# A change to a kernel

A Trainium2 kernel in raw Bass. Each change is traced through the code before it is run; then its result is given, and at the end why.

## The inputs

From the reference program:

~~~python
D_MODEL = 1024
BATCH = 1
SEQ = 256
DEPTH = 2
DEC_BATCH = 8
DEC_SEQ = 1
PAST_LEN = 256
PAGE_SIZE = 128
F32 = jnp.float32
EPS = 1e-6
POOL_WIDTH = D_MODEL // 4
POOL_GROUPS = 4
POOL_GROUP_WIDTH = POOL_WIDTH // POOL_GROUPS
POOL_WINDOWS = (2, 4, 8, 16)
POOL_PREV = max(POOL_WINDOWS) - 1
DIFF_HEADS = 4
DIFF_HEAD_DIM = D_MODEL // 16
DIFF_V_DIM = 2 * DIFF_HEAD_DIM
QK_WIDTH = DIFF_HEADS * 2 * DIFF_HEAD_DIM
ATTN_WIDTH = DIFF_HEADS * DIFF_V_DIM
Q_BLOCK = 128
SSM_WIDTH = D_MODEL // 4
SSM_GROUP_CH = 16
SSM_GROUPS = SSM_WIDTH // SSM_GROUP_CH
SSM_STATE = 64
DT_MIN = 0.001
DT_MAX = 0.1
IN_WIDTH = POOL_WIDTH + 2 * QK_WIDTH + ATTN_WIDTH + SSM_WIDTH
MIX_WIDTH = POOL_WIDTH + ATTN_WIDTH + SSM_WIDTH
NUM_BUCKETS = 32
MAX_EXACT = NUM_BUCKETS // 2
MAX_DISTANCE = 128
N_EXPERTS = 64
TOP_K = 8
N_EXPERT_GROUPS = 8
TOPK_GROUPS = 4
D_EXPERT = D_MODEL // 4
D_SHARED = D_EXPERT
ROUTED_SCALE = 2.5
kernel_name = 'hybrid_pool_diffattn_s5_moe_step'
~~~

The reference program's inputs, by name, type and shape:

~~~text
x_prompt: float32 [1, 256, 1024]
x_sample: float32 [8, 1, 1024]
cache_k: float32 [21, 2, 128, 4, 128]
cache_v: float32 [21, 2, 128, 4, 128]
state_pool: float32 [8, 2, 15, 256]
state_ssm_re: float32 [8, 2, 16, 64]
state_ssm_im: float32 [8, 2, 16, 64]
page_table: int32 [8, 2]
c_prompt: float32 [1, 1024]
c_sample: float32 [8, 1024]
rel_bias: float32 [32, 4]
w_ada: float32 [2, 1024, 6144]
b_ada: float32 [2, 6144]
norm1_g: float32 [2, 1024]
norm2_g: float32 [2, 1024]
final_g: float32 [1024]
w_in: float32 [2, 1024, 2048]
w_out: float32 [2, 1024, 1024]
pool_w: float32 [2, 4, 64, 64]
pool_scale: float32 [2, 256]
lam_q1: float32 [2, 64]
lam_k1: float32 [2, 64]
lam_q2: float32 [2, 64]
lam_k2: float32 [2, 64]
subln_g: float32 [2, 128]
ssm_a_re: float32 [2, 16, 64]
ssm_a_im: float32 [2, 16, 64]
ssm_log_dt: float32 [2, 16]
ssm_b_re: float32 [2, 16, 64, 16]
ssm_b_im: float32 [2, 16, 64, 16]
ssm_c_re: float32 [2, 16, 16, 64]
ssm_c_im: float32 [2, 16, 16, 64]
ssm_d: float32 [2, 256]
glu_w: float32 [2, 256, 256]
glu_b: float32 [2, 256]
router_w: float32 [2, 1024, 64]
router_bias: float32 [2, 64]
exp_w_gate: float32 [2, 64, 1024, 256]
exp_w_up: float32 [2, 64, 1024, 256]
exp_w_down: float32 [2, 64, 256, 1024]
shared_w_gate: float32 [2, 1024, 256]
shared_w_up: float32 [2, 1024, 256]
shared_w_down: float32 [2, 256, 1024]
~~~

## The kernel

This version passes the check below. Parts that the changes do not touch are left out, as marked.

~~~python
import math
import numpy as np
import concourse.bass as bass
from concourse import mybir
F32 = mybir.dt.float32
I32 = mybir.dt.int32
F32R = mybir.dt.float32r
ACT = mybir.ActivationFunctionType
ALU = mybir.AluOpType
AX = mybir.AxisListType
P = 128
D = 1024
KD = D // P
DEPTH = 2
NP_ = 256
NS = 8
T = NP_ + NS
NC = 1 + NS
EPS = 1e-6
POOL_W, HEADS, HD, VD = 256, 4, 64, 128
WINDOWS = (2, 4, 8, 16)
PREV = 15
ATT_W = HEADS * VD
IN_W = 2048
C_POOL, C_Q, C_K, C_V, C_U = 0, 2, 6, 10, 14
PROJ = IN_W // P
SG, SN, SCH = 16, 64, 16
SC = SG * SN // P
PAST, PAGE = 256, 128
PAGES = PAST // PAGE
ROWS = NS * HEADS * 2
NE, TOPK, NG, TOPG = 64, 8, 8, 4
PG = NE // NG
DE = 256
SCALE_R = 2.5
SEG = 2048
ADA_SEGS, IN_SEGS, OUT_SEGS = 6 * D // 256, IN_W // 256, D // 256
WIDE_ADA, WIDE_IN = ADA_SEGS // 2, IN_SEGS // 2
WIDE_OUT = WIDE_ADA + WIDE_IN
WIDE_SHARED = WIDE_OUT + 1
WIDE_EXP = WIDE_SHARED + 1
WIDE_FILLS = WIDE_EXP + NE
NARROW_SHARED = OUT_SEGS - 1
NARROW_EXP = NARROW_SHARED + 1
NARROW_FILLS = NARROW_EXP + NE
assert WIDE_FILLS % 2 == 0 and NARROW_FILLS % 2 == 0 and WIDE_EXP % 2 == 0 and NARROW_EXP % 2 == 0
NEG = -1e30
ROUND = 12582912.0
TWO_PI_A = 6.28125
TWO_PI_B = 2 * math.pi - 6.28125
R_BADA, R_N1, R_N2, R_PS, R_SD, R_GB, R_SUB, R_AR, R_AI = 0, 48, 56, 64, 66, 68, 70, 71, 79
R_ALL = R_AI + SC
BUCKET_COLS = NP_ + P + 1
K_ID = 0
K_INV = K_ID + P
K_T = K_INV + 2 * NP_
K_HALF = K_T + NP_
K_LOW = K_HALF + 2
K_CMB = K_LOW + NG * NG
K_M0 = K_CMB + NS * HEADS
K_M1 = K_M0 + 1
K_AB = K_M1 + 1
K_BKT = K_AB + NS
K_LAM = K_BKT + PAST + 1
K_ONE = K_LAM + 2 * DEPTH
K_END = K_ONE + P
# ... lines 67 to 94 left out
class Signal:
    def __init__(self, sem, per_layer):
        self.sem, self.per_layer = sem, per_layer
    def by(self, layer, k):
        return layer * self.per_layer + k
class Links:
    def __init__(self, eng, sem, per_layer):
        self.eng, self.sem, self.per_layer = eng, sem, per_layer
        self.before, self.made, self.layer = 0, 0, None
    def enter(self, layer):
        self.before, self.made, self.layer = self.made, 0, layer
    def check(self):
        assert self.made == self.per_layer, (self.made, self.per_layer)
    def leave(self):
        self.made, self.layer = self.before + DEPTH * self.per_layer, None
    def __call__(self, ins):
        self.made += 1
        ins.then_inc(self.sem, 1)
        at = self.made if self.layer is None else self.layer * self.per_layer + self.before + self.made
        self.eng.wait_ge(self.sem, at)
def program(nc, a, out):
    ctx_list = []
    def keep(cm):
        ctx_list.append(cm)
        return cm.__enter__()
    places = {}
    def sb(name, shape, dt=F32):
        places[name] = -(-nc.sbuf_base // 32) * 32
        return keep(nc.sbuf_tensor(name, shape, dt))
    def rounded(name, of, first, shape):
        return nc.alloc_sbuf_tensor_at(name, shape, F32R, offset=places[of] + 4 * first)
    def sem(name):
        return keep(nc.semaphore(name))
    def sig(name, per_layer):
        return Signal(sem(name), per_layer)
# ... lines 130 to 133 left out
    mixT = sb("mixT", [P, KD, T])
# ... lines 135 to 137 left out
    vbuf = sb("vbuf", [P, 4, PAGES, 512])
    cosT = sb("cosT", [P, SC, NP_])
    sinT = sb("sinT", [P, SC, NP_])
    oT = sb("oT", [P, HEADS, T])
# ... lines 142 to 144 left out
    scratch = sb("scratch", [P, 4224])
    prow = sb("prow", [R_ALL, P])
    hrow = sb("hrow", [P, P])
# ... lines 148 to 158 left out
    poolw = sb("poolw", [P, 2, P])
    prevrow = sb("prevrow", [NS * PREV, POOL_W])
# ... lines 161 to 177 left out
    sm = sb("sm", [P, 64])
    sp_ = sb("sp_", [P, 24, SC])
    i0 = sb("i0", [P, 2, SC, NS])
# ... lines 181 to 193 left out
    ps = keep(nc.psum_tensor("ps", [P, 8, 512], F32))
    skew = nc.dram_tensor("skew", (HEADS * P * BUCKET_COLS,), F32, kind="Internal").ap()
    ident = cst[:, K_ID:K_ID + P]
    ones = cst[:, K_ONE:K_ONE + P]
# ... lines 198 to 200 left out
    modrow = scratch[0:NC, 0:1024].rearrange("p (a b) -> p a b", a=2)
    ang = scratch[:, 1024:1024 + 4 * 512].rearrange("p (a j t) -> p a j t", a=4, j=2)
    prod = scratch[:, 0:1024].rearrange("p (g n) -> p g n", g=PAGES)
    od = scratch[0:NS * HEADS, 1024:1536]
    sbuf_s = scratch[:, 0:1024].rearrange("p (n m k) -> p n m k", n=2, m=2)
    sbuf_p = scratch[:, 1024:2048].rearrange("p (n m k) -> p n m k", n=2, m=2)
    sbuf_w = scratch[:, 2048:2560].rearrange("p (n k) -> p n k", n=2)
    sbuf_w0 = scratch[:, 2560:2816]
    sbuf_wT = scratch[:, 2816:3840].rearrange("p (n k q) -> p n k q", n=2, k=2)
    osq = scratch[:, 0:HEADS * T].rearrange("p (h t) -> p h t", h=HEADS)
    osd = scratch[:, HEADS * T:2 * HEADS * T].rearrange("p (h t) -> p h t", h=HEADS)
    rot = scratch[:, 0:3072].rearrange("p (a j t) -> p a j t", a=6, j=2)
    hs = scratch[:, 3072:3072 + 4 * T].rearrange("p (r j t) -> p r j t", r=2, j=2)
    yv = scratch[:, 0:2 * T].rearrange("p (a t) -> p a t", a=2)
    zv = scratch[:, 2 * T:4 * T].rearrange("p (a t) -> p a t", a=2)
    gv = scratch[:, 4 * T:6 * T].rearrange("p (a t) -> p a t", a=2)
    bb = scratch[:, 3072:3328].rearrange("p (r k c) -> p r k c", r=2, k=SC)
    crow2 = scratch[:, 3328:3840].rearrange("p (r t n) -> p r t n", r=2, t=2)
    pe64 = scratch[0:ROWS, 1536:1536 + PAST + 1]
    selb = oT[0:NS, :, :].rearrange("p a b -> p (a b)")[:, 0:NS * P].rearrange("p (b q) -> p b q", b=NS)
# ... lines 221 to 224 left out
    pooled = mixT[:, 0:2, :]
# ... lines 226 to 240 left out
    def plain(t):
        return t.bitcast(F32)
# ... lines 243 to 259 left out
    N_PARAM = 33
    params_loaded = sig("params_loaded", 16 * N_PARAM)
    rows_turned = sig("rows_turned", 1)
# ... lines 263 to 311 left out
    w_turned = sig("w_turned", 2 * HEADS)
    w_copied = sig("w_copied", 2 * HEADS)
    pv_made = sig("pv_made", HEADS)
    pv_copied = sig("pv_copied", HEADS)
    o_ready = sig("o_ready", 1)
    o_squared = sig("o_squared", 1)
    o_sums = sig("o_sums", 1)
    o_var = sig("o_var", 1)
    o_sd = sig("o_sd", 1)
    attn_mixed = sig("attn_mixed", 1)
    pool_sample = sig("pool_sample", 1)
    pool_prompt = sig("pool_prompt", 1)
    pool_made = sig("pool_made", 2)
    pool_mixed = sig("pool_mixed", 2)
    bu_made = sig("bu_made", SC // 2)
    bu_used = sig("bu_used", SC // 2)
    hs_ready = sig("hs_ready", SC // 2)
    y_made = sig("y_made", SC // 2)
    y_ready = sig("y_ready", 1)
# ... lines 331 to 359 left out
    N_STORE = 4 + 1 + 3 + NS + 2 + 2 * NS
# ... lines 361 to 363 left out
    def unit_wide(layer, e0, j):
        k = WIDE_SHARED + 1 + j
        return wide_loaded[k % 2], 32 * (layer * (WIDE_FILLS // 2) + k // 2 + 1) + 16 * e0
    def unit_narrow(layer, e0, j):
        k = NARROW_SHARED + 1 + j
        return narrow_loaded[k % 2], 16 * (layer * (NARROW_FILLS // 2) + k // 2 + 1) + 8 * e0
    block = keep(nc.Block())
    def wide_at(layer, f):
        return wide_loaded[f % 2], 32 * (layer * (WIDE_FILLS // 2) + f // 2 + 1)
    def narrow_at(layer, f):
        return narrow_loaded[f % 2], 16 * (layer * (NARROW_FILLS // 2) + f // 2 + 1)
    @block.sync
    def _(sp):
        def columns(w, s):
            return w[:, 256 * s:256 * s + 256].rearrange("(k p) n -> p k n", p=P)
        def seg(t):
            return t.rearrange("p (k n) -> p k n", k=KD)
# ... lines 381 to 396 left out
            def gate_up(g, u, f, slot):
                sp.wait_ge(wide_free, layer * WIDE_FILLS + f + 1)
                for j, w in enumerate((g, u)):
                    sp.dma_start(seg(wide[:, slot, j]), w.rearrange("(k p) n -> p k n", p=P)).then_inc(wide_loaded[slot], 16)
            def down(d, f, slot):
                sp.wait_ge(narrow_free, layer * NARROW_FILLS + f + 1)
                sp.dma_start(narrow[:, slot].rearrange("p (k n) -> p k n", k=2),
                             d.rearrange("(k p) n -> p k n", p=P)).then_inc(narrow_loaded[slot], 16)
# ... lines 405 to 420 left out
    def _(pool):
        gp = nc.gpsimd
        def load(sem_, dst, src):
            pool.dma_start(dst, src, allow_slow_non_contiguous=True).then_inc(sem_, 16)
        load(start_loaded, cst[:, :], a["consts"])
        for t in range(2):
# ... lines 427 to 432 left out
        chain = Links(pool, plink, 9)
        def held():
            ticks[0] += 1
            gp.tensor_tensor(tick_p[:, ticks[0] - 1:ticks[0]], cst[0:1, K_ONE:K_ONE + 1], cst[0:1, K_ONE:K_ONE + 1], ALU.add)
# ... lines 437 to 440 left out
        before = chain.made
# ... lines 442 to 456 left out
        with pool.Fori(0, DEPTH) as layer:
            chain.enter(layer)
            pool.wait_ge(params_free, layer + 1)
            n0 = [0]
            def par(dst, src):
                n0[0] += 1
                load(params_loaded.sem, dst, src)
            def rows(v):
                return v.rearrange("(k p) -> k p", p=P)
# ... lines 466 to 495 left out
            def load_k(b):
                for g in range(PAGES):
                    load(k_loaded[b % 2].sem, kbuf[:, b % 2, g, :], kcf[pages[b * PAGES + g] * DEPTH + layer])
            def load_v(b):
                for g in range(PAGES):
                    load(v_loaded[b % 4].sem, vbuf[:, b % 4, g, :], vcf[pages[b * PAGES + g] * DEPTH + layer])
            pool.wait_ge(x_ready.sem, x_ready.by(layer, 1))
            held()
            for b in range(2):
# ... lines 505 to 507 left out
            for b in range(2, NS):
                pool.wait_ge(dec_products.sem, dec_products.by(layer, b - 1))
                held()
                load_k(b)
            def store(dst, src):
                st[0] += 1
                pool.dma_start(dst, src, allow_slow_non_contiguous=True).then_inc(stores, 16)
            st = [0]
            pool.wait_ge(prows_copied.sem, prows_copied.by(layer, 1))
            held()
            for n, name in enumerate(("k_prompt", "v_prompt")):
# ... lines 519 to 521 left out
            store(out["pool_prompt"][0, layer], poolrow[:, :])
            pool.wait_ge(srows_copied.sem, srows_copied.by(layer, 1))
            held()
            store(out["k_sample"].rearrange("b l s h d -> l b (s h d)")[layer], rowsS[:, 512:1024])
            store(out["v_sample"].rearrange("b l s h d -> l b (s h d)")[layer], rowsS[:, 1024:1536])
            ps_o = out["pool_sample"].rearrange("b l t c -> l b t c")
            store(ps_o[layer, :, PREV - 1, :], rowsS[:, 1536:1792])
            pool.wait_ge(params_loaded.sem, params_loaded.by(layer, 16 * N_PARAM))
            held()
            for b in range(NS):
                store(ps_o[layer, b, 0:PREV - 1, :], prevrow[PREV * b + 1:PREV * b + PREV, :])
            pool.wait_ge(proj_made.sem, proj_made.by(layer, PROJ))
            pool.wait_ge(proj_copied_a.sem, proj_copied_a.by(layer, 1))
            pool.wait_ge(proj_copied_v.sem, proj_copied_v.by(layer, 1))
            held()
            gp.memset(ue[:, :, 0:PREV], 0.0)
# ... lines 538 to 540 left out
            L = PREV + NP_
# ... lines 542 to 545 left out
                rows_, c = slice(64 * (n % 2), 64 * (n % 2) + 64), n // 2
                chain(gp.tensor_tensor(pooled[rows_, c, 0:NP_], dest[rows_, c, PREV:], inv[rows_, c, :], ALU.mult))
                source = dest
            gp.tensor_tensor(pooled[:, :, 0:NP_], pooled[:, :, 0:NP_], ue[:, :, PREV:], ALU.subtract)\
                .then_inc(pool_prompt.sem, 1)
            for b in range(4, NS):
                pool.wait_ge(dec_pv.sem, dec_pv.by(layer, b - 3))
                held()
                load_v(b)
            pool.wait_ge(st_copied.sem, st_copied.by(layer, 1))
            held()
            for r, name in enumerate(("ssm_re_prompt", "ssm_im_prompt")):
                store(out[name][0, layer].rearrange("(k g) n -> k (g n)", g=2), strow[SC * r:SC * r + SC, 0, :])
            for r, name in enumerate(("ssm_re_sample", "ssm_im_sample")):
                o = out[name].rearrange("b l (k g) n -> l b k (g n)", g=2)[layer]
                for b in range(NS):
                    store(o[b], strow[64 * r + SC * b:64 * r + SC * b + SC, 1, :])
            pool.wait_ge(out_made.sem, out_made.by(layer, KD))
            pool.wait_ge(ssm_mixed.sem, ssm_mixed.by(layer, 1))
            held()
            gp.memset(acc, 0.0).then_inc(acc_zero.sem, 1)
            pool.wait_ge(stores, layer_stores.by(layer, 16 * st[0]))
            pool.sem_inc(cache_stored, 1)
            assert chain.made == chain.per_layer and 16 * st[0] == layer_stores.per_layer, (chain.made, st)
        yrows = projT[:, :, :].rearrange("p a b -> p (a b)")[:, 0:3 * D].rearrange("p (a b) -> p a b", a=3)
        pool.wait_ge(last["copied"], 6)
        for t in range(2):
            pool.dma_start(out["y_prompt"][0, P * t:P * t + P, :], yrows[:, t, :]).then_inc(stores, 16)
        pool.dma_start(out["y_sample"][:, 0, :], yrows[0:NS, 2, :]).then_inc(stores, 16)
        pool.wait_ge(stores, DEPTH * layer_stores.per_layer + 48)
    @block.tensor
    def _(pe):
        mm = nc.tensor.matmul
        def turn(dst, src, n):
            return nc.tensor.transpose(dst, src, ident[0:n, 0:n])
        def times_one(dst, src, n):
            return mm(dst, src, ident[0:n, 0:n], start=True, stop=True)
# ... lines 583 to 591 left out
        for h in range(HEADS):
            mm(ps[:, 4 + h, 0:PAST + 1], relbw[:, h, :], cst[0:32, K_BKT:K_BKT + PAST + 1],
               start=True, stop=True).then_inc(start_ready, 1)
        pe.wait_ge(start_copied_v, 8)
        pe.wait_ge(start_silu, 1)
# ... lines 597 to 599 left out
        mm(ps[0:ROWS, 2, 0:PAST + 1], relbs[:, :, :, :].rearrange("p a b c -> p (a b c)"),
           cst[0:32, K_BKT:K_BKT + PAST + 1], start=True, stop=True).then_inc(start_ready, 1)
        def sum_squares(bank, done):
            for k in range(KD):
                ins = mm(ps[:, bank, 0:T], ones, hT[:, k, :], start=k == 0, stop=k == KD - 1)
            ins.then_inc(done, 1)
        pe.wait_ge(start_vector, 2)
        with pe.Fori(0, DEPTH) as layer:
            def W(s, k=1):
                pe.wait_ge(s.sem, s.by(layer, k))
            W(x_ready)
            W(params_loaded, 16 * N_PARAM)
            turn(ps[:, 4, 0:R_ALL], prow[:, :], R_ALL)
            turn(ps[:, 4, P:2 * P], hrow[:, :], P)
            for c in range(2):
                ins = turn(ps[:, 5, P * c:P * c + NS * PREV], prevrow[:, P * c:P * c + P], NS * PREV)
            ins.then_inc(rows_turned.sem, 1)
            def ada_turn(q, frees=False):
                pe.wait_ge(ada_copied.sem, ada_copied.by(layer, q + 1))
                for j in range(4):
                    ins = times_one(ps[:, 2, NC * (4 * q + j):NC * (4 * q + j) + NC],
                                    modrow[:, q % 2, P * j:P * j + P], NC)
                    if frees and j == 0:
                        ins.then_inc(wide_free, 1)
                ins.then_inc(ada_turned.sem, 1)
            for q in range(WIDE_ADA):
# ... lines 626 to 629 left out
                    seg = wide[:, q % 2, j].rearrange("p (k n) -> p k n", k=KD)
                    for k in range(KD):
                        ins = mm(ps[0:NC, q % 2, 256 * j:256 * j + 256], condT[:, k, :], seg[:, k, :],
                                 start=k == 0, stop=k == KD - 1, skip_group_check=True)
                        if q >= 1 and j + k == 0:
                            ins.then_inc(wide_free, 1)
                ins.then_inc(ada_made.sem, 1)
                if q >= 1:
                    ada_turn(q - 1)
            ada_turn(WIDE_ADA - 1, True)
            W(crow_ready)
            for r in range(2):
                for t in range(2):
                    ins = turn(ps[:, 6, P * (2 * r + t):P * (2 * r + t) + P], crow2[:, r, t, :], P)
            ins.then_inc(c_turned.sem, 1)
            W(bpad_ready)
            for r in range(2):
                for t in range(2):
                    ins = turn(ps[:, 7, P * (2 * r + t):P * (2 * r + t) + P],
# ... lines 649 to 682 left out
            for b in range(NS):
                if b >= 2:
                    W(dec_products, b - 1)
                mm(ps[:, 4 + b % 2, :], selb[:, b, :], rowsS[:, 0:512], start=True, stop=True)\
                    .then_inc(q_spread.sem, 1)
            pe.wait_ge(dec_scored.sem, dec_scored.by(layer, 1))
            for g in range(PAGES):
                times_one(ps[0:ROWS, 6, P * g:P * g + P], decS[:, g, :], P)
            mm(ps[0:ROWS, 6, PAST:PAST + 1], prodm[:, :, :, :].rearrange("p a b c -> p (a b c)"), ones[:, 0:1],
               start=True, stop=True).then_inc(dec_turned.sem, 1)
            W(comb_ready)
            W(prows_copied)
            for g in range(PAGES):
                mm(ps[:, 7, 32 * g:32 * g + 32], pe64[:, P * g:P * g + P], comb[:, :], start=True, stop=True)
            mm(ps[0:NS, 7, 64:96], aps[:, :], comb[:, :], start=True, stop=True).then_inc(dec_weights.sem, 1)
            W(w32_ready)
            W(dec_products, NS)
            for b in range(NS):
                pe.wait_ge(v_loaded[b % 4].sem, v_loaded[b % 4].by(layer, 32 * (b // 4 + 1)))
                for g in range(PAGES):
                    ins = mm(ps[0:32, 5, :], w32[:, g, b, :], vbuf[:, b % 4, g, :], start=b + g == 0, stop=False)
                if b == NS - 1:
                    ins = mm(ps[0:32, 5, :], wself[:, :], rowsS[:, 1024:1536], start=False, stop=True)
                ins.then_inc(dec_pv.sem, 1)
            pe.wait_ge(dec_o_copied.sem, dec_o_copied.by(layer, 1))
            for h in range(HEADS):
                ins = times_one(ps[:, 5, 32 * h:32 * h + 32], od[:, P * h:P * h + P], 32)
            ins.then_inc(dec_o_turned.sem, 1)
            def scores(n):
                h, i = n // 2, n % 2
                keys = P * (i + 1)
                if n >= 2:
                    W(biased_ready, n - 1)
                for m in range(2):
                    rows_ = slice(HD * m, HD * m + HD)
                    ins = mm(ps[:, 2 * (n % 2) + m, 0:keys], projT[rows_, C_Q + h, P * i:P * i + P],
                             projT[rows_, C_K + h, 0:keys], start=True, stop=True, skip_group_check=True)
                ins.then_inc(scored.sem, 1)
            scores(0)
            for n in range(2 * HEADS):
# ... lines 723 to 730 left out
                ins.then_inc(w_turned.sem, 1)
                if i == 1:
                    W(w_copied, n + 1)
                    if h >= 1:
                        W(pv_copied, h)
                    mm(ps[:, 4, 0:NP_], rowsP[:, 2, P * h:P * h + P], sbuf_wT[:, h % 2, 0, :],
                       start=True, stop=False)
                    mm(ps[:, 4, P:NP_], rowsP[:, 3, P * h:P * h + P], sbuf_wT[:, h % 2, 1, P:NP_],
                       start=False, stop=True).then_inc(pv_made.sem, 1)
            W(o_squared)
            for h in range(HEADS):
                ins = mm(ps[:, h, 0:T], ones, osq[:, h, :], start=True, stop=True)
            ins.then_inc(o_sums.sem, 1)
            W(pool_prompt)
            W(pool_sample)
            W(o_ready)
            for c in range(2):
                mm(ps[:, 6 + c, 0:T], poolw[:, c, :], pooled[:, c, :], start=True, stop=True)\
                    .then_inc(pool_made.sem, 1)
            W(o_var)
            W(pv_copied, HEADS)
            def drive(p):
                if p >= 1:
                    W(bu_used, p)
                for r in range(2):
                    for j in range(2):
                        c = 2 * p + j
                        rows_ = slice(32 * (c % 4), 32 * (c % 4) + 32)
                        ins = mm(ps[:, 2 * r + j, 0:T], bbT[rows_, r, c // 4, :], projT[rows_, C_U + c // 4, :],
                                 start=True, stop=True, tile_position=(32 * (c % 4), 0))
                ins.then_inc(bu_made.sem, 1)
            drive(0)
            for p in range(SC // 2):
                W(hs_ready, p + 1)
                for j in range(2):
                    c = 2 * p + j
                    cols = slice(32 * (c % 4), 32 * (c % 4) + 32)
                    for r in range(2):
                        ins = mm(ps[cols, 4 + c // 4, 0:T], cT[:, r, c // 4, cols], hs[:, r, j, :],
                                 start=r == 0, stop=r == 1, skip_group_check=True,
                                 tile_position=(0, 32 * (c % 4)))
                ins.then_inc(y_made.sem, 1)
                if p + 1 < SC // 2:
                    drive(p + 1)
            W(st_ready)
            turn(ps[0:2 * SC, 0, 0:P], stF[:, :, :].rearrange("p a b -> p (a b)"), P)
            turn(ps[:, 1, 0:P], stS[:, :, :, :].rearrange("p a b c -> p (a b c)"), P).then_inc(st_turned.sem, 1)
            W(gelu_ready)
            W(pool_mixed, 2)
            for c in range(2):
                for k in range(2):
                    ins = mm(ps[:, 6 + c, 0:T], gluw[:, k, P * c:P * c + P], zv[:, k, :], start=k == 0, stop=k == 1)
            ins.then_inc(glu_made.sem, 1)
# ... lines 784 to 806 left out
            ins.then_inc(logits.sem, 1)
            pe.wait_ge(scores_sig.sem, scores_sig.by(layer, 1))
            for t in range(3):
                n = P if t < 2 else NS
                ins = times_one(ps[0:n, 6, NE * t:NE * t + NE], scT[:, P * t:P * t + n], NE)
            ins.then_inc(scores_turned.sem, 1)
            def product(dst, w, w_hi, x, x_hi, first, last_):
                mm(dst, w_hi, x_hi, start=first, stop=False)
                mm(dst, w_hi, x, start=False, stop=False)
                return mm(dst, w, x_hi, start=False, stop=last_)
# ... lines 817 to 831 left out
            def down(e0, j, frees):
# ... lines 833 to 836 left out
                for c in range(KD):
                    pe.wait_ge(down_added.sem, down_added.by(layer, KD * (e0 + j + 1) + max(c + 1, 3)))
                    for k in range(2):
                        cols = slice(P * c, P * c + P)
# ... lines 841 to 845 left out
            def spread(e0, j):
                W(ge_ready, e0 + j + 1)
                mm(ps[:, 4, 0:T], r_pick[:, j, :], r_gT[:, 0, :], start=True, stop=False)
                mm(ps[:, 4, 0:T], r_pick[:, j, :], r_gT[:, 1, :], start=False, stop=True).then_inc(gu_made.sem, 1)
            W(out_added, KD)
            W(low_h)
            gate_up(0, -1, None).then_inc(gu_made.sem, 1)
            W(act_step, 2)
            gate_up(0, 0, wide_free)
# ... lines 855 to 861 left out
            def step(e0, j):
                W(act_step, 3 * (e0 + j) + 2)
                gate_up(e0, j, narrow_free)
                spread(e0, j)
                down(e0, j - 1, wide_free)
# ... lines 867 to 870 left out
            down(NE, -1, narrow_free)
            pe.wait_ge(down_made.sem, down_made.by(layer, KD * (NE + 1)))
            pe.sem_inc(narrow_free, 1)
        pe.wait_ge(last["squares"], 1)
# ... lines 875 to 883 left out
    def _(se):
        act_ = nc.scalar.activation
        chain = Links(se, alink, SCALAR_LINKS)
        se.wait_ge(start_loaded, 16 * 8)
        act_(xrows[0:NC, 3, :], xrows[0:NC, 3, :], ACT.Silu).then_inc(start_silu, 1)
        for h in range(HEADS):
            se.wait_ge(start_ready, KD + h + 1)
            act_(skews[:, h, 0:PAST + 1], ps[:, 4 + h, 0:PAST + 1], ACT.Copy).then_inc(start_copied_a, 1)
        se.wait_ge(skew_moved, 16)
        se.wait_ge(start_vector, 2)
        quarter = sm[:, 0:1]
        with se.Fori(0, DEPTH) as layer:
            chain.enter(layer)
            def W(s, k=1):
                se.wait_ge(s.sem, s.by(layer, k))
            def ada_copy(q):
                W(ada_made, q + 1)
                if q >= 2:
                    W(ada_turned, q - 1)
                act_(modrow[:, q % 2, :], ps[0:NC, q % 2, :], ACT.Copy).then_inc(ada_copied.sem, 1)
            W(x_ready)
            act_(hT[:, :, :], xT[:, :, :], ACT.Square).then_inc(squares.sem, 1)
            W(rows_copied)
            for h in range(2):
                rows_ = slice(SN * h, SN * h + SN)
                ins = act_(sp_[rows_, 0, :], dtall[rows_, :].rearrange("p (k g) -> p g k", g=2)[:, h, :], ACT.Exp)
            ins.then_inc(dt_ready.sem, 1)
            W(mag_in)
            act_(sp_[:, 2, :], sp_[:, 1, :], ACT.Exp).then_inc(mag_ready.sem, 1)
            W(lam_sums)
            act_(sm[:, 4:6], sm[:, 2:4], ACT.Exp).then_inc(lam_exp.sem, 1)
            ada_copy(0)
            ada_copy(1)
            W(angle_ready, 1)
            act_(sp_[:, 7, :], sp_[:, 4, :], ACT.Sin)
            chain(act_(sp_[:, 11, :], sp_[:, 4, :], ACT.Abs))
            act_(sp_[:, 8, :], sp_[:, 11, :], ACT.Sin, bias=quarter, scale=-1.0).then_inc(sines_ready.sem, 1)
            for p in range(SC // 2):
                ada_copy(2 + 2 * p)
                ada_copy(3 + 2 * p)
                W(angle_ready, 2 + p)
                a0, a1 = ang[:, 2 * (p % 2)], ang[:, 2 * (p % 2) + 1]
                act_(sinT[:, 2 * p:2 * p + 2, :], a0, ACT.Sin)
                chain(act_(a1, a0, ACT.Abs))
                act_(cosT[:, 2 * p:2 * p + 2, :], a1, ACT.Sin, bias=quarter, scale=-1.0).then_inc(sines_ready.sem, 1)
            ada_copy(10)
            ada_copy(11)
            W(b_turned)
            act_(bbT[:, :, :, :].rearrange("p a b c -> p (a b c)"), ps[:, 7, :], ACT.Copy).then_inc(cb_copied.sem, 1)
            W(var_ready, 1)
            act_(rstd[:, :], rstd[:, :], ACT.Sqrt).then_inc(sd_ready.sem, 1)
            for c in range(0, PROJ, 2):
                W(proj_made, c + 1)
                act_(projT[:, c, :], ps[:, c % 4, 0:T], ACT.Copy).then_inc(proj_copied_a.sem, 1)
            se.wait_ge(cache_stored, layer + 1)
            W(srows_made)
# ... lines 940 to 944 left out
            for n in range(4):
                act_(rowsP[:, n, :], ps[:, n, :], ACT.Copy)
            act_(poolrow[:, :], ps[0:PREV, 7, 256:512], ACT.Copy).then_inc(prows_copied.sem, 1)
            W(dec_max)
            act_(pe64[:, :], pe64[:, :], ACT.Exp, bias=sm[0:ROWS, 9:10], accum_out=sm[0:ROWS, 10:11])\
                .then_inc(dec_exp.sem, 1)
            W(dec_pv, NS)
            act_(od, ps[0:32, 5, :], ACT.Copy).then_inc(dec_o_copied.sem, 1)
            W(dec_o_turned)
            def exps(n):
                keys = P * (n % 2 + 1)
                W(negmax, n + 1)
                for m in range(2):
                    ins = act_(sbuf_p[:, n % 2, m, 0:keys], sbuf_s[:, n % 2, m, 0:keys], ACT.Exp,
                               bias=sm[:, 12 + 2 * (n % 2) + m:13 + 2 * (n % 2) + m],
                               accum_out=sm[:, 16 + 2 * (n % 2) + m:17 + 2 * (n % 2) + m])
                ins.then_inc(probs.sem, 1)
            def turned(n):
                h, i = n // 2, n % 2
                W(w_turned, n + 1)
                if h >= 2:
                    W(pv_made, h - 1)
                act_(sbuf_wT[:, h % 2, 0:i + 1, P * i:P * i + P],
                     ps[:, 6 + n % 2, 0:P * (i + 1)].rearrange("p (t q) -> p t q", t=i + 1), ACT.Copy)\
                    .then_inc(w_copied.sem, 1)
            exps(0)
            for n in range(2 * HEADS):
# ... lines 972 to 974 left out
                if n % 2 == 1:
                    h = n // 2
                    W(pv_made, h + 1)
                    act_(oT[:, h, 0:NP_], ps[:, 4, 0:NP_], ACT.Copy).then_inc(pv_copied.sem, 1)
            W(o_ready)
            W(pv_copied, HEADS)
            act_(osq, oT[:, :, :], ACT.Square).then_inc(o_squared.sem, 1)
            W(o_var)
            act_(osd, osd, ACT.Sqrt).then_inc(o_sd.sem, 1)
            for c in range(2):
                W(pool_made, c + 1)
                act_(mixT[:, c, :], ps[:, 6 + c, 0:T], ACT.Copy, scale=pT[:, R_PS + c:R_PS + c + 1]).then_inc(pool_mixed.sem, 1)
            W(st_turned)
            act_(strow[0:2 * SC, 0, :], ps[0:2 * SC, 0, 0:P], ACT.Copy)
            act_(strow[:, 1, :], ps[:, 1, 0:P], ACT.Copy).then_inc(st_copied.sem, 1)
            W(y_ready)
            act_(zv, yv, ACT.Gelu_apprx_tanh).then_inc(gelu_ready.sem, 1)
            W(glu_made)
            for c in range(2):
                ins = act_(gv[:, c, :], ps[:, 6 + c, 0:T], ACT.Sigmoid, bias=pT[:, R_GB + c:R_GB + c + 1])
            ins.then_inc(glu_gate.sem, 1)
            W(out_added, KD)
            W(pool_prompt)
            act_(hT[:, :, :], xT[:, :, :], ACT.Square).then_inc(squares.sem, 1)
            W(ssm_mixed)
            def high_wide_part(slot, at):
                se.wait_ge(*at)
                for t in range(2):
                    act_(r_wide_hi[slot][t], wide[:, slot, t], ACT.Copy).then_inc(high_wide.sem, 1)
            def high_narrow_part(slot, at):
                se.wait_ge(*at)
                act_(r_narrow_hi[slot], narrow[:, slot], ACT.Copy).then_inc(high_narrow.sem, 1)
            W(var_ready, 2)
            act_(rstd[:, :], rstd[:, :], ACT.Sqrt).then_inc(sd_ready.sem, 1)
            high_wide_part(1, unit_wide(layer, 0, -1))
            W(h_ready, 2)
            act_(r_h_hi[:, :, :], hT[:, :, :], ACT.Copy).then_inc(high_h.sem, 1)
            W(logits)
            act_(scT, ps[0:NE, 5, 0:T], ACT.Sigmoid).then_inc(scores_sig.sem, 1)
            high_wide_part(0, unit_wide(layer, 0, 0))
            high_narrow_part(1, unit_narrow(layer, 0, -1))
            def silu_gate(e0, j):
                W(gate_made, e0 + j + 2)
                act_(silu[:, j % 2], ps[:, 0:2, 0:T], ACT.Silu).then_inc(silu_ready.sem, 1)
# ... lines 1019 to 1042 left out
        for t in range(3):
            n = P if t < 2 else NS
            se.wait_ge(last["turned"], t + 1)
            for g in range(2):
                act_(yrows[0:n, t, 512 * g:512 * g + 512], ps[0:n, 1 + 2 * t + g, :], ACT.Copy).then_inc(last["copied"], 1)
    @block.vector
    def _(dve):
        v = nc.vector
        ts, tt, stt, cp = v.tensor_scalar, v.tensor_tensor, v.scalar_tensor_tensor, v.tensor_copy
        chain = Links(dve, vlink, VECTOR_LINKS)
# ... lines 1053 to 1071 left out
        def held():
            ticks[1] += 1
            v.memset(tick_v[:, ticks[1] - 1:ticks[1]], 0.0)
        def norm(wait_sum, bank, var_done, wait_sd, A, B, done):
            wait_sum()
            ts(rstd[:, :], ps[:, bank, 0:T], 1.0 / D, EPS, ALU.mult, ALU.add).then_inc(var_done, 1)
            wait_sd()
            chain(v.reciprocal(rstd[:, :], rstd[:, :]))
# ... lines 1080 to 1089 left out
        with dve.Fori(0, DEPTH) as layer:
            chain.enter(layer)
            def W(s, k=1):
                dve.wait_ge(s.sem, s.by(layer, k))
            S = lambda n: sp_[:, n, :]
            W(params_loaded, 16 * N_PARAM)
# ... lines 1096 to 1214 left out
            chain(ins)
            tt(pooled[:, :, NP_:T], pooled[:, :, NP_:T], projT[:, 0:2, NP_:T], ALU.subtract).then_inc(pool_sample.sem, 1)
            qs = projT[:, C_Q:C_Q + HEADS, NP_:T].rearrange("p h b -> p b h")
            ks = projT[:, C_K:C_K + HEADS, NP_:T].rearrange("p h b -> p b h")
# ... lines 1219 to 1221 left out
            for b in range(NS):
                W(q_spread, b + 1)
                dve.wait_ge(k_loaded[b % 2].sem, k_loaded[b % 2].by(layer, 32 * (b // 2 + 1)))
                for g in range(PAGES):
                    ins = tt(prod[:, g, :], ps[:, 4 + b % 2, :], kbuf[:, b % 2, g, :], ALU.mult)
# ... lines 1227 to 1235 left out
            chain(v.reduce_max(sm[0:ROWS, 8:9], pe64[:, :], AX.X))
            ts(sm[0:ROWS, 9:10], sm[0:ROWS, 8:9], -1.0, None, ALU.mult).then_inc(dec_max.sem, 1)
            W(dec_exp)
            v.reciprocal(sm[0:ROWS, 11:12], sm[0:ROWS, 10:11])
# ... lines 1240 to 1249 left out
            def biased_scores(n):
# ... lines 1251 to 1261 left out
                chain(v.tensor_reduce(mx, s, AX.X, ALU.max))
                ts(sm[:, 12 + 2 * (n % 2):14 + 2 * (n % 2)], mx, -1.0, None, ALU.mult).then_inc(negmax.sem, 1)
            def weights(n):
                keys = P * (n % 2 + 1)
                W(probs, n + 1)
                if n >= 2:
                    W(w_turned, n - 1)
                p_ = sbuf_p[:, n % 2]
                rs = sm[:, 24:26]
                chain(v.reciprocal(rs, sm[:, 16 + 2 * (n % 2):18 + 2 * (n % 2)]))
                tt(sm[:, 26:27], rs[:, 1:2], neglam, ALU.mult)
                chain(ts(sbuf_w0[:, 0:keys], p_[:, 0, 0:keys], rs[:, 0:1], None, ALU.mult))
                stt(sbuf_w[:, n % 2, 0:keys], p_[:, 1, 0:keys], sm[:, 26:27], sbuf_w0[:, 0:keys], ALU.mult, ALU.add)\
                    .then_inc(w_ready.sem, 1)
            biased_scores(0)
            for n in range(2 * HEADS):
                if n + 1 < 2 * HEADS:
                    biased_scores(n + 1)
                weights(n)
            W(dec_o_turned)
            for h in range(HEADS):
                ins = cp(oT[:, h, NP_:T], ps[:, 5, 32 * h:32 * h + 32].rearrange("p (b h) -> p h b", h=HEADS)[:, h, :])
            ins.then_inc(o_ready.sem, 1)
            W(w_ready, 2 * HEADS)
            W(o_sums)
            ts(osd, ps[:, 0:HEADS, 0:T], 1.0 / VD, EPS, ALU.mult, ALU.add).then_inc(o_var.sem, 1)
            W(o_sd)
            W(pv_copied, HEADS)
            W(o_ready)
            chain(v.reciprocal(osd, osd))
            chain(tt(osd, osd, oT[:, :, :], ALU.mult))
            ts(mixT[:, 2:6, :], osd, sm[:, 7:8], None, ALU.mult).then_inc(attn_mixed.sem, 1)
            W(attn_mixed)
            for p in range(SC // 2):
                W(bu_made, p + 1)
                if p >= 1:
                    W(y_made, p)
                C, Sn = cosT[:, 2 * p:2 * p + 2, :], sinT[:, 2 * p:2 * p + 2, :]
                br, bi = ps[:, 0:2, 0:NP_], ps[:, 2:4, 0:NP_]
                R = lambda n: rot[:, n]
                tt(R(0), C, br, ALU.mult)
                tt(R(1), Sn, bi, ALU.mult)
                tt(R(2), C, bi, ALU.mult)
                chain(tt(R(3), Sn, br, ALU.mult))
                for r in range(2):
                    ins = tt(hs[:, r, :, NP_:T], ps[:, 2 * r:2 * r + 2, NP_:T], i0[:, r, 2 * p:2 * p + 2, :], ALU.add)
                ins.then_inc(bu_used.sem, 1)
                tt(R(0), R(0), R(1), ALU.add)
                chain(tt(R(2), R(2), R(3), ALU.subtract))
                for j in range(2):
                    mag = sp_[:, 2, 2 * p + j:2 * p + j + 1].to_broadcast([P, NP_])
                    v.tensor_tensor_scan(R(4)[:, j, :], mag, R(0)[:, j, :], 0.0, ALU.mult, ALU.add)
                    ins = v.tensor_tensor_scan(R(5)[:, j, :], mag, R(2)[:, j, :], 0.0, ALU.mult, ALU.add)
                chain(ins)
                tt(R(0), C, R(4), ALU.mult)
                tt(R(1), Sn, R(5), ALU.mult)
                tt(R(2), Sn, R(4), ALU.mult)
                chain(tt(R(3), C, R(5), ALU.mult))
                tt(hs[:, 0, :, 0:NP_], R(0), R(1), ALU.subtract)
                tt(hs[:, 1, :, 0:NP_], R(2), R(3), ALU.add).then_inc(hs_ready.sem, 1)
                W(hs_ready, p + 1)
                for r in range(2):
                    cp(stF[:, r, 2 * p:2 * p + 2], hs[:, r, :, NP_ - 1])
                    ins = cp(stS[:, r, :, 2 * p:2 * p + 2], hs[:, r, :, NP_:T].rearrange("p k b -> p b k"))
                if p == SC // 2 - 1:
                    ins.then_inc(st_ready.sem, 1)
            W(y_made, SC // 2)
            W(st_ready)
            for c in range(2):
                ins = stt(yv[:, c, :], projT[:, C_U + c, :], pT[:, R_SD + c:R_SD + c + 1], ps[:, 4 + c, 0:T], ALU.mult, ALU.add)
            ins.then_inc(y_ready.sem, 1)
            W(glu_gate)
            tt(mixT[:, 6:8, :], zv, gv, ALU.mult).then_inc(ssm_mixed.sem, 1)
            for c in range(KD):
                W(out_made, c + 1)
                g = modT[:, 16 + c, :]
                tt(sm[:, 32 + 8 * (c % 2):40 + 8 * (c % 2)], ps[:, c % 4, NP_:T], g[:, 1:NC], ALU.mult)
                chain(stt(xT[:, c, 0:NP_], ps[:, c % 4, 0:NP_], g[:, 0:1], xT[:, c, 0:NP_], ALU.mult, ALU.add))
                tt(xT[:, c, NP_:T], xT[:, c, NP_:T], sm[:, 32 + 8 * (c % 2):40 + 8 * (c % 2)], ALU.add).then_inc(out_added.sem, 1)
            W(out_added, KD)
            norm(lambda: W(sumsq, 2), 4, var_ready.sem, lambda: W(sd_ready, 2), scA[:, 1], modT[:, 24:32, :], h_ready.sem)
            def low_wide_part(slot, e0, j):
                for t in range(2):
                    W(high_wide, 2 * (e0 + j + 1) + t + 1)
                    tt(r_wide[:, slot, t], wide[:, slot, t], plain(r_wide_hi[slot][t]), ALU.subtract).then_inc(low_wide.sem, 1)
            def low_narrow_part(slot, e0, j):
                W(high_narrow, e0 + j + 2)
                tt(r_narrow[:, slot], narrow[:, slot], plain(r_narrow_hi[slot]), ALU.subtract).then_inc(low_narrow.sem, 1)
# ... lines 1350 to 1396 left out
            def add(e0, j, chunks):
                n = e0 + j + 1
                if chunks[0] == 0:
                    W(down_added, KD * n + 3)
                for c in chunks:
                    W(down_made, KD * n + c + 1)
                    tt(acc[:, c, :], acc[:, c, :], ps[:, 5 + c % 3, 0:T], ALU.add).then_inc(down_added.sem, 1)
# ... lines 1404 to 1425 left out
            def pick_expert(slot, e):
                col = cst[0:NE, K_ID + e:K_ID + e + 1] if isinstance(e, int) else cst[0:NE, bass.ds(K_ID + e, 1)]
                ts(r_pick[:, slot, :], ones[0:NE, :], col, None, ALU.mult).then_inc(ge_ready.sem, 1)
            activate(0, -1)
            low_narrow_part(1, 0, -1)
# ... lines 1431 to 1436 left out
            low_narrow_part(0, 0, 0)
            dve.wait_ge(acc_zero.sem, acc_zero.by(layer, 1))
            def unit(e0, j, wide_too, narrow_too):
                activate(e0, j)
                pick_expert(j, e0 + j + 2)
                if wide_too:
                    low_wide_part(j, e0, j + 2)
                if narrow_too:
                    low_narrow_part(1 - j, e0, j + 1)
# ... lines 1446 to 1455 left out
                stt(xT[:, c, 0:NP_], acc[:, c, 0:NP_], modT[:, 40 + c, 0:1], xT[:, c, 0:NP_], ALU.mult, ALU.add)
            chain(tt(acc[:, :, NP_:T], acc[:, :, NP_:T], modT[:, 40:48, 1:NC], ALU.mult))
            tt(xT[:, :, NP_:T], xT[:, :, NP_:T], acc[:, :, NP_:T], ALU.add).then_inc(x_ready.sem, 1)
            chain.check()
        chain.leave()
        norm(lambda: dve.wait_ge(last["sumsq"], 1), 0, last["var"], lambda: dve.wait_ge(last["sd"], 1),
             finalg, None, last["h"])
    for cm in reversed(ctx_list):
        cm.__exit__(None, None, None)
SCALAR_LINKS, VECTOR_LINKS = 5, 132
OUTPUTS = [
    ("y_prompt", (1, NP_, D)), ("y_sample", (NS, 1, D)),
    ("k_prompt", (1, DEPTH, NP_, HEADS, 2 * HD)), ("v_prompt", (1, DEPTH, NP_, HEADS, VD)),
    ("pool_prompt", (1, DEPTH, PREV, POOL_W)),
    ("ssm_re_prompt", (1, DEPTH, SG, SN)), ("ssm_im_prompt", (1, DEPTH, SG, SN)),
    ("k_sample", (NS, DEPTH, 1, HEADS, 2 * HD)), ("v_sample", (NS, DEPTH, 1, HEADS, VD)),
    ("pool_sample", (NS, DEPTH, PREV, POOL_W)),
    ("ssm_re_sample", (NS, DEPTH, SG, SN)), ("ssm_im_sample", (NS, DEPTH, SG, SN)),
]
def kernel(**inputs):
# ... lines 1476 to 1478 left out
    arrays, ins = {}, {}
    for name, x in [*inputs.items(), ("consts", shape_constants())]:
        x = np.ascontiguousarray(x)
        arrays[f"in_{name}"] = x
        ins[name] = nc.dram_tensor(f"in_{name}", x.shape, mybir.dt.from_np(x.dtype), kind="ExternalInput").ap()
    outs = {name: nc.dram_tensor(f"out_{name}", shape, F32, kind="ExternalOutput").ap() for name, shape in OUTPUTS}
# ... lines 1485 to 1488 left out
~~~

## The check

Each version is built for the chip and then run in the instruction-level simulator with its race detector on. The run must end, and the outputs must be finite and agree with the reference within bounds. A version can fail by a data race, a semaphore race, a deadlock, NaN or inf, wrong values, a read of memory that it has not written, or a refusal by the build. The simulator fills memory that was never written with NaN and refuses most reads of bytes that still belong to an earlier tile.

## Change 1, to the kernel above

~~~diff
--- before.py
+++ after.py
@@ -41,6 +41,7 @@
 WIDE_EXP = WIDE_SHARED + 1
 WIDE_FILLS = WIDE_EXP + NE
 NARROW_SHARED = OUT_SEGS - 1
+ADA_EARLY = 6
 NARROW_EXP = NARROW_SHARED + 1
 NARROW_FILLS = NARROW_EXP + NE
 assert WIDE_FILLS % 2 == 0 and NARROW_FILLS % 2 == 0 and WIDE_EXP % 2 == 0 and NARROW_EXP % 2 == 0
@@ -207,8 +208,9 @@
     sbuf_w = scratch[:, 2048:2560].rearrange("p (n k) -> p n k", n=2)
     sbuf_w0 = scratch[:, 2560:2816]
     sbuf_wT = scratch[:, 2816:3840].rearrange("p (n k q) -> p n k q", n=2, k=2)
-    osq = scratch[:, 0:HEADS * T].rearrange("p (h t) -> p h t", h=HEADS)
-    osd = scratch[:, HEADS * T:2 * HEADS * T].rearrange("p (h t) -> p h t", h=HEADS)
+    vflat = vbuf[:, :, :, :].rearrange("p a g n -> p (a g n)")
+    osq = vflat[:, 0:HEADS * T].rearrange("p (h t) -> p h t", h=HEADS)
+    osd = vflat[:, HEADS * T:2 * HEADS * T].rearrange("p (h t) -> p h t", h=HEADS)
     rot = scratch[:, 0:3072].rearrange("p (a j t) -> p a j t", a=6, j=2)
     hs = scratch[:, 3072:3072 + 4 * T].rearrange("p (r j t) -> p r j t", r=2, j=2)
     yv = scratch[:, 0:2 * T].rearrange("p (a t) -> p a t", a=2)
@@ -318,6 +320,7 @@
     o_sums = sig("o_sums", 1)
     o_var = sig("o_var", 1)
     o_sd = sig("o_sd", 1)
+    o_normed = sig("o_normed", 1)
     attn_mixed = sig("attn_mixed", 1)
     pool_sample = sig("pool_sample", 1)
     pool_prompt = sig("pool_prompt", 1)
@@ -608,12 +611,6 @@
             def W(s, k=1):
                 pe.wait_ge(s.sem, s.by(layer, k))
             W(x_ready)
-            W(params_loaded, 16 * N_PARAM)
-            turn(ps[:, 4, 0:R_ALL], prow[:, :], R_ALL)
-            turn(ps[:, 4, P:2 * P], hrow[:, :], P)
-            for c in range(2):
-                ins = turn(ps[:, 5, P * c:P * c + NS * PREV], prevrow[:, P * c:P * c + P], NS * PREV)
-            ins.then_inc(rows_turned.sem, 1)
             def ada_turn(q, frees=False):
                 pe.wait_ge(ada_copied.sem, ada_copied.by(layer, q + 1))
                 for j in range(4):
@@ -636,6 +633,13 @@
                 ins.then_inc(ada_made.sem, 1)
                 if q >= 1:
                     ada_turn(q - 1)
+                if q == ADA_EARLY - 1:
+                    W(params_loaded, 16 * N_PARAM)
+                    turn(ps[:, 4, 0:R_ALL], prow[:, :], R_ALL)
+                    turn(ps[:, 4, P:2 * P], hrow[:, :], P)
+                    for c in range(2):
+                        ins = turn(ps[:, 5, P * c:P * c + NS * PREV], prevrow[:, P * c:P * c + P], NS * PREV)
+                    ins.then_inc(rows_turned.sem, 1)
             ada_turn(WIDE_ADA - 1, True)
             W(crow_ready)
             for r in range(2):
@@ -737,18 +741,6 @@
                        start=True, stop=False)
                     mm(ps[:, 4, P:NP_], rowsP[:, 3, P * h:P * h + P], sbuf_wT[:, h % 2, 1, P:NP_],
                        start=False, stop=True).then_inc(pv_made.sem, 1)
-            W(o_squared)
-            for h in range(HEADS):
-                ins = mm(ps[:, h, 0:T], ones, osq[:, h, :], start=True, stop=True)
-            ins.then_inc(o_sums.sem, 1)
-            W(pool_prompt)
-            W(pool_sample)
-            W(o_ready)
-            for c in range(2):
-                mm(ps[:, 6 + c, 0:T], poolw[:, c, :], pooled[:, c, :], start=True, stop=True)\
-                    .then_inc(pool_made.sem, 1)
-            W(o_var)
-            W(pv_copied, HEADS)
             def drive(p):
                 if p >= 1:
                     W(bu_used, p)
@@ -760,8 +752,23 @@
                                  start=True, stop=True, tile_position=(32 * (c % 4), 0))
                 ins.then_inc(bu_made.sem, 1)
             drive(0)
+            W(o_squared)
+            W(o_ready)
+            W(w_copied, 2 * HEADS)
+            for h in range(HEADS):
+                ins = mm(ps[:, 4 + h, 0:T], ones, osq[:, h, :], start=True, stop=True)
+            ins.then_inc(o_sums.sem, 1)
             for p in range(SC // 2):
+                if p + 1 < SC // 2:
+                    drive(p + 1)
                 W(hs_ready, p + 1)
+                if p == 0:
+                    W(pool_prompt)
+                    W(pool_sample)
+                    W(o_var)
+                    for c in range(2):
+                        mm(ps[:, 6 + c, 0:T], poolw[:, c, :], pooled[:, c, :], start=True, stop=True)\
+                            .then_inc(pool_made.sem, 1)
                 for j in range(2):
                     c = 2 * p + j
                     cols = slice(32 * (c % 4), 32 * (c % 4) + 32)
@@ -770,8 +777,6 @@
                                  start=r == 0, stop=r == 1, skip_group_check=True,
                                  tile_position=(0, 32 * (c % 4)))
                 ins.then_inc(y_made.sem, 1)
-                if p + 1 < SC // 2:
-                    drive(p + 1)
             W(st_ready)
             turn(ps[0:2 * SC, 0, 0:P], stF[:, :, :].rearrange("p a b -> p (a b)"), P)
             turn(ps[:, 1, 0:P], stS[:, :, :, :].rearrange("p a b c -> p (a b c)"), P).then_inc(st_turned.sem, 1)
@@ -903,6 +908,8 @@
                 act_(modrow[:, q % 2, :], ps[0:NC, q % 2, :], ACT.Copy).then_inc(ada_copied.sem, 1)
             W(x_ready)
             act_(hT[:, :, :], xT[:, :, :], ACT.Square).then_inc(squares.sem, 1)
+            for q in range(ADA_EARLY):
+                ada_copy(q)
             W(rows_copied)
             for h in range(2):
                 rows_ = slice(SN * h, SN * h + SN)
@@ -912,22 +919,21 @@
             act_(sp_[:, 2, :], sp_[:, 1, :], ACT.Exp).then_inc(mag_ready.sem, 1)
             W(lam_sums)
             act_(sm[:, 4:6], sm[:, 2:4], ACT.Exp).then_inc(lam_exp.sem, 1)
-            ada_copy(0)
-            ada_copy(1)
+            ada_copy(ADA_EARLY)
+            ada_copy(ADA_EARLY + 1)
             W(angle_ready, 1)
             act_(sp_[:, 7, :], sp_[:, 4, :], ACT.Sin)
             chain(act_(sp_[:, 11, :], sp_[:, 4, :], ACT.Abs))
             act_(sp_[:, 8, :], sp_[:, 11, :], ACT.Sin, bias=quarter, scale=-1.0).then_inc(sines_ready.sem, 1)
             for p in range(SC // 2):
-                ada_copy(2 + 2 * p)
-                ada_copy(3 + 2 * p)
+                if ADA_EARLY + 2 + p < WIDE_ADA:
+                    ada_copy(ADA_EARLY + 2 + p)
                 W(angle_ready, 2 + p)
                 a0, a1 = ang[:, 2 * (p % 2)], ang[:, 2 * (p % 2) + 1]
                 act_(sinT[:, 2 * p:2 * p + 2, :], a0, ACT.Sin)
                 chain(act_(a1, a0, ACT.Abs))
                 act_(cosT[:, 2 * p:2 * p + 2, :], a1, ACT.Sin, bias=quarter, scale=-1.0).then_inc(sines_ready.sem, 1)
-            ada_copy(10)
-            ada_copy(11)
+            assert ADA_EARLY + 2 + SC // 2 >= WIDE_ADA
             W(b_turned)
             act_(bbT[:, :, :, :].rearrange("p a b c -> p (a b c)"), ps[:, 7, :], ACT.Copy).then_inc(cb_copied.sem, 1)
             W(var_ready, 1)
@@ -993,6 +999,8 @@
             for c in range(2):
                 ins = act_(gv[:, c, :], ps[:, 6 + c, 0:T], ACT.Sigmoid, bias=pT[:, R_GB + c:R_GB + c + 1])
             ins.then_inc(glu_gate.sem, 1)
+            W(o_normed)
+            act_(mixT[:, 2:6, :], osd, ACT.Copy, scale=sm[:, 7:8]).then_inc(attn_mixed.sem, 1)
             W(out_added, KD)
             W(pool_prompt)
             act_(hT[:, :, :], xT[:, :, :], ACT.Square).then_inc(squares.sem, 1)
@@ -1283,19 +1291,8 @@
                 ins = cp(oT[:, h, NP_:T], ps[:, 5, 32 * h:32 * h + 32].rearrange("p (b h) -> p h b", h=HEADS)[:, h, :])
             ins.then_inc(o_ready.sem, 1)
             W(w_ready, 2 * HEADS)
-            W(o_sums)
-            ts(osd, ps[:, 0:HEADS, 0:T], 1.0 / VD, EPS, ALU.mult, ALU.add).then_inc(o_var.sem, 1)
-            W(o_sd)
-            W(pv_copied, HEADS)
-            W(o_ready)
-            chain(v.reciprocal(osd, osd))
-            chain(tt(osd, osd, oT[:, :, :], ALU.mult))
-            ts(mixT[:, 2:6, :], osd, sm[:, 7:8], None, ALU.mult).then_inc(attn_mixed.sem, 1)
-            W(attn_mixed)
             for p in range(SC // 2):
                 W(bu_made, p + 1)
-                if p >= 1:
-                    W(y_made, p)
                 C, Sn = cosT[:, 2 * p:2 * p + 2, :], sinT[:, 2 * p:2 * p + 2, :]
                 br, bi = ps[:, 0:2, 0:NP_], ps[:, 2:4, 0:NP_]
                 R = lambda n: rot[:, n]
@@ -1303,9 +1300,6 @@
                 tt(R(1), Sn, bi, ALU.mult)
                 tt(R(2), C, bi, ALU.mult)
                 chain(tt(R(3), Sn, br, ALU.mult))
-                for r in range(2):
-                    ins = tt(hs[:, r, :, NP_:T], ps[:, 2 * r:2 * r + 2, NP_:T], i0[:, r, 2 * p:2 * p + 2, :], ALU.add)
-                ins.then_inc(bu_used.sem, 1)
                 tt(R(0), R(0), R(1), ALU.add)
                 chain(tt(R(2), R(2), R(3), ALU.subtract))
                 for j in range(2):
@@ -1313,6 +1307,11 @@
                     v.tensor_tensor_scan(R(4)[:, j, :], mag, R(0)[:, j, :], 0.0, ALU.mult, ALU.add)
                     ins = v.tensor_tensor_scan(R(5)[:, j, :], mag, R(2)[:, j, :], 0.0, ALU.mult, ALU.add)
                 chain(ins)
+                if p >= 1:
+                    W(y_made, p)
+                for r in range(2):
+                    ins = tt(hs[:, r, :, NP_:T], ps[:, 2 * r:2 * r + 2, NP_:T], i0[:, r, 2 * p:2 * p + 2, :], ALU.add)
+                ins.then_inc(bu_used.sem, 1)
                 tt(R(0), C, R(4), ALU.mult)
                 tt(R(1), Sn, R(5), ALU.mult)
                 tt(R(2), Sn, R(4), ALU.mult)
@@ -1323,6 +1322,9 @@
                 for r in range(2):
                     cp(stF[:, r, 2 * p:2 * p + 2], hs[:, r, :, NP_ - 1])
                     ins = cp(stS[:, r, :, 2 * p:2 * p + 2], hs[:, r, :, NP_:T].rearrange("p k b -> p b k"))
+                if p == 0:
+                    W(o_sums)
+                    ts(osd, ps[:, 4:4 + HEADS, 0:T], 1.0 / VD, EPS, ALU.mult, ALU.add).then_inc(o_var.sem, 1)
                 if p == SC // 2 - 1:
                     ins.then_inc(st_ready.sem, 1)
             W(y_made, SC // 2)
@@ -1330,6 +1332,11 @@
             for c in range(2):
                 ins = stt(yv[:, c, :], projT[:, C_U + c, :], pT[:, R_SD + c:R_SD + c + 1], ps[:, 4 + c, 0:T], ALU.mult, ALU.add)
             ins.then_inc(y_ready.sem, 1)
+            W(o_sd)
+            W(o_ready)
+            W(pv_copied, HEADS)
+            chain(v.reciprocal(osd, osd))
+            tt(osd, osd, oT[:, :, :], ALU.mult).then_inc(o_normed.sem, 1)
             W(glu_gate)
             tt(mixT[:, 6:8, :], zv, gv, ALU.mult).then_inc(ssm_mixed.sem, 1)
             for c in range(KD):
@@ -1462,7 +1469,7 @@
              finalg, None, last["h"])
     for cm in reversed(ctx_list):
         cm.__exit__(None, None, None)
-SCALAR_LINKS, VECTOR_LINKS = 5, 132
+SCALAR_LINKS, VECTOR_LINKS = 5, 131
 OUTPUTS = [
     ("y_prompt", (1, NP_, D)), ("y_sample", (NS, 1, D)),
     ("k_prompt", (1, DEPTH, NP_, HEADS, 2 * HD)), ("v_prompt", (1, DEPTH, NP_, HEADS, VD)),
~~~

### Trace

1. The diff, in order.
- `ADA_EARLY = 6` is added.
- `osq`, `osd` move from `scratch` to `vbuf` floats 0:1056 and 1056:2112.
- Signal `o_normed` is added.
- PE: the `params_loaded` wait and the `rows_turned` transposes (banks 4, 5) move behind ada trip q=5.
- PE: sums of squares move behind `drive(0)`, into banks 4..7. The pool matmuls (banks 6, 7) move into p=0. `drive(p+1)` moves ahead of the y matmuls.
- ACT: ada copies 0..5 come before `W(rows_copied)`, 6 and 7 after `lam_exp`, one per p afterwards. ACT now writes `mixT[:, 2:6]`.
- DVE: the osd block is split into `o_var` at p=0 and `o_normed` after `y_ready`. The sample part of `hs` with `bu_used` moves behind the scans.
- `VECTOR_LINKS` goes from 132 to 131.

2. Link count. Two chains are removed (reciprocal and multiply) and one is added (reciprocal). The other chains in the p loop stay. 132 - 2 + 1 = 131, so `chain.check()` holds. No scalar chain changes.

3. Ada order on PE and ACT. `ada_copy(q)` waits for `ada_made` q+1 and, from q=2, `ada_turned` q-1.
- q=0: PE makes 1, ACT copies 1.
- q=1: PE makes 2, and `ada_turn(0)` waits for copied 1.
- q=5: made 6; `ada_turn(4)` waits for copied 5, which ACT reaches with made 5 and turned 3. Copy 5 needs turned 4, given by `ada_turn(3)`. PE then turns the rows and DVE can start on them.
- q=7: `ada_turn(6)` needs copied 7, given by `ada_copy(6)` after `lam_exp`. In the old order the first turn needed copied 1, also behind `lam_exp`, so `lam_exp` did not depend on a later PE turn.
- Last: p = 0..3 copy 8, 9, 10, 11, twelve in all. Copy 11 needs turned 10, from `ada_turn(9)` and copied 10.

Before `angle_ready` 2+p, the old code had done 4+2p copies and the new one has done 9+p, which is more at every p (at p=3, 12 against 10). No wait there gains a cycle. The wait on bank reuse in the ada trip is left out.

4. Can early `modrow` writes hit live data? `modrow` is `scratch[0:9, 0:1024]`. ACT writes it after `W(x_ready)`, the end of the DVE work of the former layer. The printed parameter-phase views are `ang` at 1024:3072, `bb` at 3072 and `crow2` at 3328, all disjoint. The DVE body of that phase is partly left out. Bank 2 is written by `ada_turn(0)` earlier than before; at layer 0 it held the start bias, and PE has waited `start_vector` 2 while ACT waited both that and `x_ready`. The copy of that bias is not printed, but no printed line contradicts this.

5. Banks 4, 5 for the moved row transposes: ada uses banks 0, 1, 2 only, and the former layer's readers ended before `x_ready`. `wide_free` increments keep their number and order.

6. `vbuf` as the home of `osq`. Size: 2 * 4 * 264 = 2112 floats of 4096. Is V still being read? The last reader is the PE product for b=7, and ACT waits `W(dec_pv, NS)` before `od`, hence before `osq`. The V DMAs were awaited on PE by full counts (`32 * (b // 4 + 1)`) before those matmuls. The next V loads that are printed use dec_pv waits; the first ones of a layer follow the Pool wait on `x_ready`, though their loop body is left out. `osd` is last read by ACT ahead of `W(out_added, KD)`, and that wait covers the read if PE waits for `attn_mixed` before the output projection (step 12); then the rounded aliases that ACT writes afterwards come later even if placed on `vbuf`.

7. `drive(0)` without the old waits. It writes banks 0..3, which held scores n=6 and n=7. DVE reads them in `biased_scores(6)` and `biased_scores(7)`, issued before `weights(6)` and `weights(7)`. PE's turn of n=7 needs `sbuf_w` of `weights(7)`, and `W(w_copied, 8)` precedes the last PV; ACT's `probs` in turn needed `negmax` 8. So the reads are over. ACT's copy of PV is in bank 4, another bank.

8. Sums of squares in banks 4..7. Bank 4: `o_squared` follows ACT's `W(pv_copied, HEADS)`. Bank 5: `W(o_ready)` follows DVE's copies. Banks 6, 7: `W(w_copied, 2 * HEADS)`. All four are closed. The Trainium skill's PSUM page says the accumulate bits are cleared per bank and quadrant by a first matmul; each sum has its own bank and is one closed group.

9. `rot` and `hs` over old scratch data. DVE starts them after `W(bu_made, 1)`. PE issued the last PV, reading `sbuf_wT` (2816:3840), before `drive(0)`; the skill's TensorE page says matmuls complete in program order. `sbuf_s` reads and `sbuf_p` writes by ACT ended with `probs` 8. `sbuf_w` was read by turns before `drive(0)`. Closed.

10. The p loop by hand.
- p=0: DVE takes bu_made 1, gives bu_used 1 without a y wait, then hs_ready 1, then waits `o_sums`. PE issued the sums before `drive(1)`, so there is no cycle. `drive(1)` waits bu_used 1, after all reads of banks 0..3. PE then waits hs_ready 1 and `o_var`; only then do pool (6, 7) and y (4, 5) overwrite the sums.
- p=1: DVE takes bu_made 2, waits y_made 1 before touching `hs`, gives bu_used 2. PE gave y_made 1 before `drive(2)` asks for bu_used 2.
- p=3: no further drive; y_made 4 ends it.

`R(0)`, `R(2)` are read after the chain on `R(3)`; scans after the next chain. The sample `hs` bytes are written before the chain on the last `R(3)` and before `hs_ready`, so PE and the state copies see them. The added `ts` does not rebind `ins`, so `st_ready` stays on the last state copy.

11. Norm tail. ACT's Sqrt waits `o_var` and gives `o_sd`, before needing pool_made, which PE gives after `o_var`. DVE waits `o_sd`, chains the reciprocal, multiplies, gives `o_normed`, and only then waits `glu_gate`. ACT gives `glu_gate` first, then takes `o_normed`: no cycle. `yv`, `zv`, `gv` in scratch 0:1584 no longer meet `osd`. `ACT.Copy` with a `[P, 1]` scale is a legal form, and `sm[:, 7:8]` was written by DVE before `o_normed`.

12. Does PE wait for ACT's `mixT[:, 2:6]`? The output projection's head is in left-out lines. `attn_mixed` remains a one-per-layer signal; if PE waited only on `ssm_mixed`, DVE order would no longer cover it. This stays the one open point.

13. Weighing: no printed line gives a fault. The riskiest access is `osq`/`osd` over `vbuf`, closed by `W(dec_pv, NS)` and, for the next layer, `x_ready`. The remaining risk is the unseen `attn_mixed` wait on PE and unseen scratch use in the parameter phase. The forecast is a pass.

Verdict before the run: it passes the check (chance of passing: 86 in 100).

### Result

The version passed the check.

## Why change 1 passed

A near version was refused by the build:

~~~text
AssertionError: tensor_tensor on nc.gpsimd: divide with in0 dt.float32, in1 dt.float32 and out dt.float32 has no Pool-engine datapath: with a floating-point out the Pool engine runs only pow, or add, subtract and mult on floating-point inputs (neuron-cc: NCC_IBIR766 "the Pool engine only supports pow/add/subtract/mult for float TensorTensor", or NCC_IXCG966 / NCC_IXCG083 when in0 is a 32- or 64-bit integer); use nc.vector.tensor_tensor
  line 1489, in kernel: program(nc, ins, outs)
  line 423, in program: @block.gpsimd
  line 559, in _: gp.tensor_tensor(osd, oT[:, :, :], osd, ALU.divide).then_inc(o_normed.sem, 1)
~~~

From that version to this one:

~~~diff
--- before.py
+++ after.py
@@ -556,6 +556,4 @@
                 held()
                 load_v(b)
-            pool.wait_ge(o_sd.sem, o_sd.by(layer, 1))
-            gp.tensor_tensor(osd, oT[:, :, :], osd, ALU.divide).then_inc(o_normed.sem, 1)
             pool.wait_ge(st_copied.sem, st_copied.by(layer, 1))
             held()
@@ -990,6 +988,4 @@
             W(o_var)
             act_(osd, osd, ACT.Sqrt).then_inc(o_sd.sem, 1)
-            W(o_normed)
-            act_(mixT[:, 2:6, :], osd, ACT.Copy, scale=sm[:, 7:8]).then_inc(attn_mixed.sem, 1)
             for c in range(2):
                 W(pool_made, c + 1)
@@ -1004,4 +1000,6 @@
                 ins = act_(gv[:, c, :], ps[:, 6 + c, 0:T], ACT.Sigmoid, bias=pT[:, R_GB + c:R_GB + c + 1])
             ins.then_inc(glu_gate.sem, 1)
+            W(o_normed)
+            act_(mixT[:, 2:6, :], osd, ACT.Copy, scale=sm[:, 7:8]).then_inc(attn_mixed.sem, 1)
             W(out_added, KD)
             W(pool_prompt)
@@ -1335,4 +1333,9 @@
                 ins = stt(yv[:, c, :], projT[:, C_U + c, :], pT[:, R_SD + c:R_SD + c + 1], ps[:, 4 + c, 0:T], ALU.mult, ALU.add)
             ins.then_inc(y_ready.sem, 1)
+            W(o_sd)
+            W(o_ready)
+            W(pv_copied, HEADS)
+            chain(v.reciprocal(osd, osd))
+            tt(osd, osd, oT[:, :, :], ALU.mult).then_inc(o_normed.sem, 1)
             W(glu_gate)
             tt(mixT[:, 6:8, :], zv, gv, ALU.mult).then_inc(ssm_mixed.sem, 1)
~~~

The change splits the attention normalisation. DVE produces `o_normed`, and ACT then writes `mixT[:, 2:6, :]`. The split could break in which engine divides and in the order of the two `osd` steps.

The passing version issues `chain(v.reciprocal(osd, osd))`, then `tt(osd, osd, oT[:, :, :], ALU.mult).then_inc(o_normed.sem, 1)`, both on DVE. The chain's wait orders the in-place read after the reciprocal. `W(o_sd)` stands before both, and ACT's `W(o_normed)` stands before its copy.

The near version made the same quotient with `gp.tensor_tensor(osd, oT[:, :, :], osd, ALU.divide)`. The message names that line: with floating-point output, Pool's tensor_tensor runs only pow, or add, subtract and mult on floating-point inputs. That rule comes from the message; the GPSIMD page does not list it.

Moving the work to DVE adds one link: 132 - 2 + 1 = 131, as `VECTOR_LINKS` says. The shown difference leaves that constant alone, so the near version would have made 130 links against it. `chain.check()` would likely have refused it next (not run).

The moved storage holds as well. `W(dec_pv, NS)` on ACT comes before `osq` overwrites `vbuf`, and PE's `W(o_var)` keeps the pool and y matmuls off banks 4 to 7 until DVE has read the sums.

On a chip. No chip run of this version is shown, and a pass in the simulator leaves that open.

The trace in hindsight. The forecast was right. Step 11 decided the part that the near version broke: reciprocal and multiply on DVE, with `glu_gate` given before ACT takes `o_normed`. Steps 6, 8 and 10 closed the storage and bank reuse. The recounts agree: 131 links, 9+p against 4+2p ada copies, 2112 of 4096 floats, scratch to 1584. Steps 3, 4, 6, 7 and 12 met left-out lines; step 11 took the write of `sm[:, 7:8]` from unprinted DVE code. The pass settles step 12's doubt about PE and `mixT[:, 2:6]`, and the scratch doubt, for the simulator's race detector only.

To carry over. When a normalisation is moved between engines, check that the new engine has the ALU operation for the operand dtypes (a float divide in tensor_tensor is refused on Pool), and recount the chained links against the declared total.
